# A change to a kernel

A Trainium2 kernel in raw Bass. Each change is traced through the code before it is run; then its result is given, and at the end why.

## The inputs

From the reference program:

~~~python
D_MODEL = 1024
BATCH = 1
SEQ = 1024
DEPTH = 1
HEAD_DIM = 64
NSA_HEADS = 8
NSA_KV = 2
SWA_HEADS = 8
SWA_KV = 2
SWA_WINDOW = 128
NSA_CMP_LEN = 32
NSA_CMP_STRIDE = 16
NSA_CMP_HIDDEN = 4 * HEAD_DIM
NSA_SEL_LEN = 64
NSA_TOP_N = 16
NSA_WINDOW = 512
BLOCK_Q = 128
SEL_Q_BLOCK = 64
D_FF = 4 * D_MODEL
LN_EPS = 1e-5
NEG_INF = -1e30
FORCE_SCORE = 1e9
NSA_Q = NSA_HEADS * HEAD_DIM
NSA_KVW = NSA_KV * HEAD_DIM
SWA_Q = SWA_HEADS * HEAD_DIM
SWA_KVW = SWA_KV * HEAD_DIM
IN_SIZES = (NSA_Q, NSA_KVW, NSA_KVW, NSA_KVW, NSA_KVW, NSA_KVW, NSA_KVW, 3 * NSA_HEADS, SWA_Q, SWA_KVW, SWA_KVW, D_MODEL, D_MODEL)
IN_COLS = sum(IN_SIZES)
kernel_name = "nsa_swa_sink_hybrid_deepnorm"
_drawn_inputs = setup_inputs
def setup_inputs(seed: int = 0) -> dict:
    key = jax.random.key(seed)
    ks = jax.random.split(key, 18)
    beta = (8.0 * DEPTH) ** -0.25
    def nrm(k, shape, scale):
        return jax.random.normal(k, shape, jnp.float32) * scale
    return {
        "x": nrm(ks[0], (BATCH, SEQ, D_MODEL), 1.0),
        "w_in": nrm(ks[1], (DEPTH, D_MODEL, IN_COLS), D_MODEL ** -0.5),
        "cmp_pos_k": nrm(ks[2], (DEPTH, NSA_CMP_LEN, HEAD_DIM), 0.02),
        "cmp_w1_k": nrm(ks[3], (DEPTH, NSA_CMP_LEN, HEAD_DIM, NSA_CMP_HIDDEN), (NSA_CMP_LEN * HEAD_DIM) ** -0.5),
        "cmp_w2_k": nrm(ks[4], (DEPTH, NSA_CMP_HIDDEN, HEAD_DIM), NSA_CMP_HIDDEN ** -0.5),
        "cmp_pos_v": nrm(ks[5], (DEPTH, NSA_CMP_LEN, HEAD_DIM), 0.02),
        "cmp_w1_v": nrm(ks[6], (DEPTH, NSA_CMP_LEN, HEAD_DIM, NSA_CMP_HIDDEN), (NSA_CMP_LEN * HEAD_DIM) ** -0.5),
        "cmp_w2_v": nrm(ks[7], (DEPTH, NSA_CMP_HIDDEN, HEAD_DIM), NSA_CMP_HIDDEN ** -0.5),
        "sink_logits": nrm(ks[8], (DEPTH, SWA_HEADS), 0.5),
        "w_branch_a": nrm(ks[9], (DEPTH, NSA_Q, D_MODEL), beta * NSA_Q ** -0.5),
        "w_branch_b": nrm(ks[10], (DEPTH, SWA_Q, D_MODEL), beta * SWA_Q ** -0.5),
        "w_out": nrm(ks[11], (DEPTH, D_MODEL, D_MODEL), beta * D_MODEL ** -0.5),
        "ln1_g": 1.0 + nrm(ks[12], (DEPTH, D_MODEL), 0.02),
        "ln1_b": nrm(ks[13], (DEPTH, D_MODEL), 0.02),
        "w_up": nrm(ks[14], (DEPTH, D_MODEL, D_FF), D_MODEL ** -0.5),
        "w_down": nrm(ks[15], (DEPTH, D_FF, D_MODEL), beta * D_FF ** -0.5),
        "ln2_g": 1.0 + nrm(ks[16], (DEPTH, D_MODEL), 0.02),
        "ln2_b": nrm(ks[17], (DEPTH, D_MODEL), 0.02),
    }
def setup_inputs(seed=0):
    import zlib
    import numpy as np
    out = dict(_drawn_inputs(seed))
    spreads = {}
    factors = {'cmp_pos_k': 8.0,
     'cmp_w1_k': 8.0,
     'cmp_w2_k': 7.933,
     'cmp_pos_v': 8.0,
     'cmp_w1_v': 3.642,
     'sink_logits': 8.0,
     'ln1_g': 2.774,
     'ln2_g': 8.172,
     'ln2_b': 8.219,
     'ln1_b': 6.667}
    for name, (base, spread) in spreads.items():
        noise = np.random.default_rng([zlib.crc32(name.encode()), seed]).standard_normal(out[name].shape)
        drawn = base * np.exp(spread * noise) if base else spread * noise
        out[name] = __import__('jax').numpy.asarray(drawn.astype(out[name].dtype))
    for name, factor in factors.items():
        out[name] = (out[name] * factor).astype(out[name].dtype)
    return out
~~~

## The kernel

This version passes the check below. Parts that the changes do not touch are left out, as marked.

~~~python
from contextlib import ExitStack
import numpy as np
import concourse.bass as bass
from concourse import mybir
F32 = mybir.dt.float32
F32R = mybir.dt.float32r
ALU = mybir.AluOpType
ACT = mybir.ActivationFunctionType
P = 128
SEQ = 1024
D_MODEL = 1024
HEAD_DIM = 64
HEADS = 8
KV = 2
R = HEADS // KV
# ... lines 16 to 25 left out
KT = D_MODEL // P
HALF = 512
CB = 64
CT = CMP_LEN * HEAD_DIM // P
# ... lines 30 to 52 left out
def mixer(u):
    return "swa" if u["kind"] == "swa" else "nsa"
def at_least(engine, sem, count):
    if not (isinstance(count, int) and count <= 0):
        engine.wait_ge(sem, count)
def attention_units():
    units, step, part, seg, block = [], 0, 0, 0, 0
    for kind, g, qb in ([("swa", g, qb) for g in range(KV) for qb in range(QB)]
# ... lines 61 to 68 left out
        elif kind == "slc":
            keys = (qb + 1) * P
            u["parts"] = [[{"r": r, "what": "slc", "key0": 0, "keys": keys, "score0": 0,
                            "table0": SEQ + P - keys, "at": 0}] for r in range(R)]
            u["blocks"] = [("slc", kb, kb * P) for kb in range(qb + 1)]
        else:
            first = max(0, qb - NSA_WINDOW // P)
            keys = (qb + 1 - first) * P
            width = NSA_WINDOW + P
            u["parts"] = [[{"r": r, "what": "cmp", "key0": 0, "keys": CB, "score0": keys,
                            "table0": 0, "at": width},
                           {"r": r, "what": "win", "key0": first * P, "keys": keys, "score0": 0,
                            "table0": width - keys, "at": 0}] for r in range(R)]
            u["blocks"] = [("win", kb, (kb - first) * P) for kb in range(first, qb + 1)] + [("cmp", 0, width)]
# ... lines 83 to 92 left out
        step += u["last_of_step"]
        units.append(u)
    return units, step, seg, block
def attention_orders(units, mixer, q_free, score_free, block_free):
    def cost(kind, u, i):
        if kind in ("scores", "maxima", "exp", "scale"):
            keys = [s["keys"] for s in u["parts"][i]]
            return {"scores": sum(2 * max(0.11, n / 2400) for n in keys), "maxima": sum(0.07 + n / 960 for n in keys),
# ... lines 101 to 110 stand in the diff
    swa = [u for u in units if u["kind"] == "swa"]
    ends_of_step = [u for u in units if u["last_of_step"]]
    work = {"stage_high": [(u, 0) for u in steps], "stage_low": [(u, 0) for u in steps],
            "out_low": [(u, 0) for u in ends_of_step], "out": [(u, 0) for u in ends_of_step], "sinks": [(u, 0) for u in swa],
            **{k: parts for k in ("scores", "maxima", "exp", "sums", "scale")},
            **{k: blocks for k in ("turn", "high", "low", "weigh")}, "gate_piece": [(None, n) for n in range(GATES * KT)],
            "gate_out": [(None, b) for b in range(GATES)],
            "split_high": [(None, b) for b in range(GATES + 2)], "split_low": [(None, b) for b in range(GATES + 2)]}
    turns = TURNS[mixer]
    if mixer == "swa":
        ends = {kind: [0.0] * (2 if kind.startswith("split") else 0) for kind in work}
# ... lines 122 to 127 stand in the diff
        return {"stage_high": {"scores": q_free[min(n, len(q_free) - 1)]}, "stage_low": {"stage_high": n + 1},
                "scores": {"stage_low": u["step"] + 1, "maxima": score_free[min(n, len(score_free) - 1)]},
                "maxima": {"scores": n + 1, "turn": block_free[u["number"]]},
                "sinks": {"turn": block_free[u["number"]]},
                "exp": {"maxima": n + 1, "sinks": u["step"] + 1 if u["kind"] == "swa" else 0},
# ... lines 133 to 138 stand in the diff
    free = dict.fromkeys(engines, 0.0)
    orders = {engine: [] for engine in engines}
    while any(len(ends[kind]) < len(work[kind]) for kind in work):
        ready = []
        for engine, kinds in engines.items():
            for rank, kind in enumerate(kinds):
                n = len(ends[kind])
                if n == len(work[kind]):
                    continue
                need = needs(kind, *work[kind][n], n)
                if all(len(ends[k]) >= count for k, count in need.items()):
                    start = max([free[engine]] + [ends[k][count - 1] + HANDOVER for k, count in need.items() if count > 0])
                    ready.append((start, rank, engine, kind, n))
        start, _, engine, kind, n = min(ready)
        u, i = work[kind][n]
        free[engine] = start + cost(kind, u, i)
        ends[kind].append(free[engine])
        orders[engine].append((kind, u, i))
    return orders
def layer(nc, x, w_in, pos_k, w1_k, w2_k, pos_v, w1_v, w2_v, sinks, w_branch_a, w_branch_b, w_out,
# ... lines 159 to 164 left out
    def sem(name):
        return ctx.enter_context(nc.semaphore(name))
# ... lines 167 to 177 left out
    qb_ = sb("qb", 18, [P, 4, SEQ])
# ... lines 179 to 181 left out
    w_raw = [sb(f"w_raw{i}", 34 + 4 * i, [P, KT, P]) for i in range(2)]
    w_hi = [sb(f"w_hi{i}", 42 + 4 * i, [P, KT, P], F32R) for i in range(2)]
    w_lo = [sb(f"w_lo{i}", 50 + 4 * i, [P, KT, P], F32R) for i in range(2)]
# ... lines 185 to 191 left out
    pt_hi, pt_lo, q_st, o_sum, m_neg, row_l, row_s = {}, {}, {}, {}, {}, {}, {}
# ... lines 193 to 195 left out
        q_st[m] = [sb(f"q_st_{m}{i}", q_at + 2 * i, [P, R, P], F32R) for i in range(2)]
# ... lines 197 to 212 left out
    for i, what in enumerate(("slc", "win", "swa")):
# ... lines 214 to 218 left out
    obh = sb("obh", 154, [P, 4, SEQ], F32R)
    obl = sb("obl", 186, [P, 4, SEQ], F32R)
# ... lines 221 to 275 left out
    product_done = [sem(f"product_done{i}") for i in range(2)]
# ... lines 277 to 287 left out
    cmp_done = sem("cmp_done")
# ... lines 289 to 292 left out
    v_turned = sem("v_turned")
# ... lines 294 to 298 left out
    q_hi_ready = sem("q_hi_ready")
    q_lo_ready = sem("q_lo_ready")
# ... lines 301 to 306 left out
    probs_turned = sem("probs_turned")
    pt_hi_ready = sem("pt_hi_ready")
    pt_lo_ready = sem("pt_lo_ready")
    values_done = sem("values_done")
    o_low_ready = sem("o_low_ready")
    o_ready = sem("o_ready")
    oa_hi_ready = sem("oa_hi_ready")
# ... lines 314 to 319 stand in the diff
    wb_loaded = [sem(f"wb_loaded{i}") for i in range(2)]
    wb_hi_ready = [sem(f"wb_hi_ready{i}") for i in range(2)]
    wb_lo_ready = [sem(f"wb_lo_ready{i}") for i in range(2)]
    sg_ready = [sem(f"sg_ready{i}") for i in range(2)]
    y_done = [sem(f"y_done{i}") for i in range(2)]
    gated = [sem(f"gated{i}") for i in range(2)]
    merged_ready = sem("merged_ready")
# ... lines 327 to 370 left out
        before = last_unit_of.get(u["buffer"])
# ... lines 372 to 376 left out
    for m, banks in SCORE_BANKS.items():
        holds, at_bank = [(0, 0)] * len(banks), 0
        for u in units:
            for p in u["parts"] if mixer(u) == m else []:
# ... lines 381 to 392 left out
    def probs(u):
        return {"swa": p_swa[u["step"] % 2], "slc": p_slc, "wc": p_wc}[u["kind"]]
    def slope(u, s):
        return float(SLOPES[(0 if u["kind"] == "swa" else HEADS) + R * u["g"] + s["r"]])
    def turn_bank(u, t):
        return TURN_BANKS[mixer(u)][t % TURNS[mixer(u)]]
    def query_scale(u, r):
        return float(np.float32(-HEAD_DIM ** -0.5 / slope(u, {"r": r})))
    def table(u, s):
        if s["what"] == "cmp":
            return t_cmp[:, u["qb"], :]
        t = {"slc": t_slc, "win": t_win, "swa": t_swa}[s["what"]]
# ... lines 405 to 410 stand in the diff
    GATE_USE = 3
    NSA_USE = GATE_USE + KT
    UP_USE = ((len(W_COLS) + 1) // 2, len(W_COLS) // 2)
    def wait_taken(engine, slot, uses):
        if GATE_USE < uses <= NSA_USE:
            engine.wait_ge(gate_copied[slot], uses - GATE_USE)
        elif uses > 0:
            engine.wait_ge(product_taken[slot], uses if uses <= GATE_USE else uses - KT)
# ... lines 419 to 423 left out
    def _(sp):
        def load_x(n, slot, tile, loaded, used):
            at_least(sp, used[slot], n)
            sp.dma_start(x_raw[slot][:, :], x[0, bass.ds(tile * P, P), :]).then_inc(loaded[slot], 16)
        def load_w(slot, n, src):
            at_least(sp, w_lo_ready[slot], n)
            sp.dma_start(w_raw[slot][:, :, :], src).then_inc(w_loaded[slot], 16)
        def load_row(slot, n, src):
            at_least(sp, row_lo_ready[slot], n)
# ... lines 433 to 444 left out
        sp.dma_start(sink_row[:, :], sinks[0].partition_broadcast(P)).then_inc(sinks_in, 16)
        for b in range(2, 2 * GATE_USE + 2):
# ... lines 447 to 451 left out
        for j in range(KT - 1):
            load_w(0, j + GATE_USE + 1, columns(w_in, (j + 1) * P + COL_GATE_A))
            load_w(1, j + GATE_USE + 1, columns(w_in, (j + 1) * P + COL_GATE_B))
# ... lines 455 to 468 left out
        for b in range(2 * NSA_USE + 4, len(W_COLS)):
            load_block(b)
        def load_branches(j):
            slot = j % 2
            for side, w in enumerate((w_branch_a, w_branch_b)):
                sp.dma_start(w_raw[slot][:, 4 * side:4 * side + 4, :], columns(w, j * P)).then_inc(wb_loaded[slot], 16)
# ... lines 475 to 481 stand in the diff
        sp.wait_ge(probs_ready, SEGS)
        load_gates(0)
        load_gates(1)
        for j in range(KT):
            if 1 <= j < KT - 1:
                sp.wait_ge(wb_lo_ready[(j + 1) % 2], (j + 1) // 2)
                load_branches(j + 1)
            at_least(sp, wo_lo_ready, j)
# ... lines 490 to 493 left out
        for slot in range(2):
            sp.wait_ge(wb_lo_ready[slot], KT // 2)
            load_w(slot, UP_USE[slot], columns(w_up, slot * P))
        sp.wait_ge(merged_ready, KT)
        sp.wait_ge(y_done[1], KT)
# ... lines 499 to 505 left out
        for slot in range(CHUNK):
            load_row(slot, 0, w_down[0, slot * P:(slot + 1) * P, :])
        for slot in range(CHUNK):
            load_w(slot, UP_USE[slot] + 1, columns(w_up, (CHUNK + slot) * P))
# ... lines 510 to 517 left out
        for slot in range(CHUNK):
# ... lines 519 to 527 left out
    def _(pool):
# ... lines 529 to 549 left out
        def place_sinks(u):
            at_least(pool, probs_turned, u["buffer_free"])
            keys = u["parts"][0][0]["keys"]
            pool.tensor_copy(probs(u)[:, :, keys], sink_neg[:, R * u["g"]:R * (u["g"] + 1)]).then_inc(sinks_placed, 1)
        def scale_probs(u, part):
            pool.wait_ge(scale_ready, u["part0"] + part + 1)
            for s in u["parts"][part]:
                row = probs(u)[:, s["r"], s["at"]:s["at"] + s["keys"]]
                gate_col = BRANCHES * (R * u["g"] + s["r"]) + {"cmp": 0, "slc": 1, "win": 2, "swa": 0}[s["what"]]
                pool.tensor_scalar(row, row, row_s[mixer(u)][:, u["number"] % 2, s["column"]:s["column"] + 1],
                                   1.0 if u["kind"] == "swa" else gate[:, u["qb"], gate_col:gate_col + 1],
                                   ALU.mult, ALU.mult).then_inc(probs_ready, 1)
        pool.wait_ge(consts_done, 1)
        for what, u, i in orders["swa"]["pool"]:
            if what == "sinks":
                place_sinks(u)
            else:
                scale_probs(u, i)
# ... lines 568 to 572 left out
        for kind in range(2):
            for g in range(KV):
                seq = kcs[2 * kind + g][:, :].rearrange("p (c t two) -> p two t c", t=CT // 2, two=2)
                for late in range(2):
                    rows = slice(late * CT // 2, (late + 1) * CT // 2)
                    pos = posT[:, kind * CT + late * CT // 2:kind * CT + (late + 1) * CT // 2]
                    pool.tensor_tensor(cx[kind][:, rows, g, 0:CB - 1], seq[:, 0, :, late:late + CB - 1],
                                       pos.unsqueeze(2).to_broadcast([P, CT // 2, CB - 1]),
                                       ALU.add).then_inc(cx_ready, 1)
        pool.wait_ge(product_done[0], UP_USE[0])
        pool.iota(t_slc[:, :], [[-1, SEQ + P]], base=SEQ, channel_multiplier=1,
                  allow_small_or_imprecise_dtypes=True).then_inc(masks_ready, 1)
        pool.memset(t_cmp[:, :, :], 0.0).then_inc(masks_ready, 1)
        pool.wait_ge(masks_ready, 2)
        pool.affine_select(out=t_slc[:, :], in_=t_slc[:, :], pattern=[[-1, SEQ + P]], compare_op=ALU.is_ge,
                           fill=MASKED, base=SEQ, channel_multiplier=1).then_inc(masks_ready, 1)
# ... lines 589 to 597 stand in the diff
        def norm_affine(t):
            pool.wait_ge(normed, t + 1)
            pool.tensor_tensor(acc[:, t, :], acc[:, t, :], ln_g[:, :], ALU.mult).then_inc(ln_scaled, 1)
            pool.wait_ge(ln_scaled, t + 1)
            pool.tensor_tensor(acc[:, t, :], acc[:, t, :], ln_b[:, :], ALU.add).then_inc(ln_done, 1)
        pool.wait_ge(ln_in, 32)
        for t in range(QB):
            norm_affine(t)
        for t in range(QB):
            pool.wait_ge(h_turned, t + 1)
            pool.tensor_scalar(acc[:, t, :], acc[:, t, :], ALPHA, 1.0, ALU.mult, ALU.mult).then_inc(residual_ready, 1)
        with pool.Fori(0, CHUNKS) as c:
            for slot in range(CHUNK):
                pool.wait_ge(relu_ready[slot], c + 1)
                pool.wait_ge(ul_ready[slot], c + 1)
                pool.tensor_tensor(usq[slot][:, :], relu[slot][:, :], relu[slot][:, :],
                                   ALU.mult).then_inc(usq_ready[slot], 1)
# ... lines 615 to 618 left out
    def _(act):
        def split_x(n, slot, tile):
            act.wait_ge(x_turned[slot], n + 1)
            act.activation(xh[:, :, bass.ds(tile * P, P)], tiles(4 + 2 * slot), ACT.Copy).then_inc(xh_ready[slot], 1)
        def split_w(slot, n):
            act.wait_ge(w_loaded[slot], (n + 1) * 16)
            at_least(act, product_done[slot], n)
            act.activation(w_hi[slot][:, :, :], w_raw[slot][:, :, :], ACT.Copy).then_inc(w_hi_ready[slot], 1)
# ... lines 627 to 631 left out
        def keys_high(what, slot, n):
            act.wait_ge(product_done[slot], n + 1)
            for g in range(KV):
                rows = slice(g * HEAD_DIM, (g + 1) * HEAD_DIM)
                for to in range(2):
                    act.activation(k_hi[what][to * HEAD_DIM:(to + 1) * HEAD_DIM, g, :], wide(2 * slot)[rows, :],
                                   ACT.Copy).then_inc(kv_hi_ready, 1)
        def values_high(what, i):
            act.wait_ge(v_turned, i + 1)
            for g in range(KV):
                act.activation(v_hl[what][:, :, g, 0:HEAD_DIM], tiles(4)[:, :, g * HEAD_DIM:(g + 1) * HEAD_DIM],
                               ACT.Copy).then_inc(v_hi_ready, 1)
        def product_out(dst, slot, n):
            act.wait_ge(product_done[slot], n + 1)
            act.activation(dst, wide(2 * slot), ACT.Copy).then_inc(product_taken[slot], 1)
# ... lines 647 to 658 left out
        def stage_queries(u):
            step = u["step"]
            at_least(act, scores_done, q_free[step])
            for r in range(R):
                rows = slice((r % 2) * HEAD_DIM, (r % 2 + 1) * HEAD_DIM)
                act.activation(q_st[mixer(u)][step % 2][rows, r, :],
                               heads_out(u)[rows, 2 * u["g"] + r // 2, u["qb"] * P:(u["qb"] + 1) * P],
                               ACT.Copy, scale=query_scale(u, r)).then_inc(q_hi_ready, 1)
        def exps(u, part):
            p, m = probs(u), mixer(u)
            for s in u["parts"][part]:
# ... lines 670 to 672 left out
                if u["kind"] == "swa":
                    act.wait_ge(sinks_placed, u["step"] + 1)
                row = p[:, s["r"], s["at"]:s["at"] + s["keys"] + (u["kind"] == "swa")]
                act.activation(row, row, ACT.Exp, scale=-1.0, bias=m_neg[m][:, n, c:c + 1],
                               accum_out=row_l[m][:, n, c:c + 1]).then_inc(exp_done, 1)
        def turned_high(u, i):
            t, m = u["block0"] + i, mixer(u)
            rows = CB if u["blocks"][i][0] == "cmp" else P
            act.wait_ge(probs_turned, t + 1)
            at_least(act, values_done, t - PT_RING + 1)
            act.activation(pt_hi[m][t % PT_RING][0:rows, :, :],
                           ps[0:rows, turn_bank(u, t), :].rearrange("p (r q) -> p r q", r=R),
                           ACT.Copy).then_inc(pt_hi_ready, 1)
        def outputs_low(u):
            act.wait_ge(values_done, u["block0"] + len(u["blocks"]))
            at_least(act, o_ready, 2 * u["step"])
# ... lines 689 to 694 stand in the diff
            at_least(act, gate_stored[side], 16 * j)
            act.activation(gate_raw[side][:, :], wide(2 * side), ACT.Copy).then_inc(gate_copied[side], 1)
        def attention(m):
            for what, u, i in orders[m]["act"]:
                if what == "stage_high":
                    stage_queries(u)
                elif what == "exp":
                    exps(u, i)
                elif what == "high":
                    turned_high(u, i)
                elif what == "out_low":
# ... lines 706 to 711 stand in the diff
        split_w(0, NSA_USE + 1)
        act.wait_ge(o_ready, 2 * SWA_STEPS)
        act.wait_ge(product_done[0], NSA_USE + 1)
        for g in range(KV):
            rows = slice(g * HEAD_DIM, (g + 1) * HEAD_DIM)
            act.activation(kcs[g][0:HEAD_DIM, :], wide(0)[rows, :], ACT.Copy).then_inc(kc_ready, 1)
            act.activation(kcs[g][HEAD_DIM:P, 0:SEQ - 1], wide(0)[rows, 1:SEQ],
                           ACT.Copy).then_inc(kc_ready if g == 0 else product_taken[0], 1)
        split_w(1, NSA_USE + 1)
        for i in range(2):
            product_out(qa[:, 2 * i, :], 0, NSA_USE + 1 + i)
            split_w(0, NSA_USE + 2 + i)
            split_w(1, NSA_USE + 2 + i)
        act.wait_ge(hidden_done, 1)
        act.activation(g_in[:, :], ps[:, HIDDEN_BANK, :], ACT.Copy).then_inc(hidden_copied, 1)
        act.wait_ge(gelu_step, 3)
        act.activation(g_u[:, :], g_t[:, :], ACT.Tanh, scale=float(GELU_IN)).then_inc(tanh_done, 1)
        act.wait_ge(hidden_done, 1)
        act.activation(obh[:, :, :], qb_[:, :, :], ACT.Copy).then_inc(ob_hi_ready, 1)
        keys_high("slc", 0, NSA_USE + 3)
        split_w(0, NSA_USE + 4)
        act.wait_ge(cmp_done, 1)
        act.activation(k_hi["cmp"][:, :, :], ps[:, SMALL_BANK, 0:P].rearrange("p (g c) -> p g c", g=KV),
                       ACT.Copy).then_inc(cmp_hi_ready, 1)
        act.activation(v_hl["cmp"][0:CB, 0, :, 0:HEAD_DIM],
                       ps[0:CB, SMALL_BANK, P:2 * P].rearrange("p (g d) -> p g d", g=KV),
                       ACT.Copy).then_inc(cmp_hi_ready, 1)
        product_out(vT[:, :], 1, NSA_USE + 3)
        split_w(1, NSA_USE + 4)
        keys_high("win", 0, NSA_USE + 4)
# ... lines 742 to 758 stand in the diff
                act.wait_ge(gates_back[slot], i * 32 + 32)
                act.activation(sg[slot][:, :, :], sg[slot][:, :, :], ACT.Sigmoid).then_inc(sg_ready[slot], 1)
                act.wait_ge(wo_loaded, i * 32 + 16 * (slot + 1))
                act.activation(wo_hi[:, i * 2 + slot, :], wo_raw[:, :], ACT.Copy).then_inc(wo_hi_ready, 1)
                if more:
                    branch_high(slot, i + 1)
        act.wait_ge(o_ready, 2 * STEPS)
        act.wait_ge(values_done, BLOCKS)
        for half in range(2):
            act.activation(oah[:, 2 * half:2 * half + 2, :], qa[:, 2 * half:2 * half + 2, :],
                           ACT.Copy).then_inc(oa_hi_ready, 1)
# ... lines 770 to 773 left out
        def stage_merged(slot, n, tile):
            at_least(act, mix_done[slot], n)
            act.activation(mst_hi[slot][:, :, :], merged[:, :, bass.ds(tile * P, P)],
                           ACT.Copy).then_inc(mst_hi_ready[slot], 1)
# ... lines 778 to 780 left out
        act.wait_ge(y_done[1], KT)
        act.wait_ge(merged_ready, KT - 1)
        for slot in range(2):
            act.activation(mst_hi[slot][:, 0:KT - 1, :], merged[:, 0:KT - 1, slot * P:(slot + 1) * P],
                           ACT.Copy).then_inc(mst_head_hi, 1)
        act.wait_ge(merged_ready, KT)
        for slot in range(2):
            act.activation(mst_hi[slot][:, KT - 1, :], merged[:, KT - 1, slot * P:(slot + 1) * P],
                           ACT.Copy).then_inc(mst_hi_ready[slot], 1)
        act.wait_ge(y_done[0], KT)
# ... lines 791 to 795 left out
        for slot in range(2):
# ... lines 797 to 799 left out
        for t in range(QB):
            act.wait_ge(h_turned, t + 1)
            act.activation(hh[:, :, t * P:(t + 1) * P], tiles(4 + 2 * (t % 2)), ACT.Copy).then_inc(hh_ready, 1)
        def relu_out(slot, c):
            act.wait_ge(product_done[slot], c + (UP_USE[slot] + 1))
            at_least(act, usq_ready[slot], c)
            act.activation(relu[slot][:, :], wide(2 * slot), ACT.Relu).then_inc(relu_ready[slot], 1)
        def hidden_high(slot, c, parity):
            act.wait_ge(usq_ready[slot], c + 1)
            at_least(act, down_done, (c - 1) * 16)
            act.activation(uh[parity][:, slot, :], usq[slot][:, :], ACT.Copy).then_inc(uh_ready[slot], 1)
        def down_weights(c):
            for slot in range(CHUNK):
                act.wait_ge(row_loaded[slot], (c + 1) * 16)
                at_least(act, down_done, c * 16)
                act.activation(wd_hi[slot][:, :], row_raw[slot][:, :], ACT.Copy).then_inc(row_hi_ready[slot], 1)
# ... lines 816 to 824 left out
        for slot in range(CHUNK):
            split_w(slot, UP_USE[slot] + 1)
            relu_out(slot, 0)
        for slot in range(CHUNK):
# ... lines 829 to 847 left out
    def _(dve):
        def split_x(n, slot, tile):
            dve.wait_ge(xh_ready[slot], n + 1)
            cols = bass.ds(tile * P, P)
            dve.tensor_tensor(xl[:, :, cols], tiles(4 + 2 * slot), xh[:, :, cols],
                              ALU.subtract).then_inc(xl_ready[slot], 1)
        def split_w(slot, n):
            dve.wait_ge(w_hi_ready[slot], n + 1)
            dve.tensor_tensor(w_lo[slot][:, :, :], w_raw[slot][:, :, :], w_hi[slot][:, :, :],
                              ALU.subtract).then_inc(w_lo_ready[slot], 1)
# ... lines 858 to 864 left out
        def keys_low(what, slot, number):
            dve.wait_ge(kv_hi_ready, 4 * number + 4)
            for g in range(KV):
                rows = slice(g * HEAD_DIM, (g + 1) * HEAD_DIM)
                for to in range(2):
                    last = dve.tensor_tensor(k_lo[what][to * HEAD_DIM:(to + 1) * HEAD_DIM, g, :], wide(2 * slot)[rows, :],
                                             k_hi[what][rows, g, :], ALU.subtract)
                    last.then_inc(product_taken[slot] if g and to else kv_lo_ready, 1)
        def values_low(what, number):
            dve.wait_ge(v_hi_ready, 2 * number + 2)
            for g in range(KV):
                dve.tensor_tensor(v_hl[what][:, :, g, HEAD_DIM:P], tiles(4)[:, :, g * HEAD_DIM:(g + 1) * HEAD_DIM],
                                  v_hl[what][:, :, g, 0:HEAD_DIM], ALU.subtract).then_inc(v_lo_ready, 1)
        def product_out(dst, slot, n):
            dve.wait_ge(product_done[slot], n + 1)
            dve.tensor_copy(dst, wide(2 * slot)).then_inc(product_taken[slot], 1)
        split_w(0, 0)
        split_w(1, 0)
        split_w(0, 1)
        keys_low("swa", 0, 0)
        split_w(1, 1)
        dve.wait_ge(sinks_in, 16)
        dve.tensor_scalar(sink_neg[:, :], sink_row[:, :], -1.0, None, ALU.mult).then_inc(consts_done, 1)
        split_w(0, 2)
        values_low("swa", 0)
        product_out(qb_[:, 1, :], 1, 1)
        split_w(1, 2)
        split_w(0, 3)
# ... lines 893 to 909 stand in the diff
            dve.wait_ge(scores_done, u["part0"] + part + 1)
            row = score_row(u["part0"] + part)
            for s in u["parts"][part]:
                c, h = s["column"], R * u["g"] + s["r"]
                start = sink_neg[:, h:h + 1] if u["kind"] == "swa" else 3e38
                dve.tensor_tensor_reduce(out=p[:, s["r"], s["at"]:s["at"] + s["keys"]],
                                         in0=row[:, s["score0"]:s["score0"] + s["keys"]],
                                         in1=table(u, s), scale=slope(u, s), scalar=start, op0=ALU.add, op1=ALU.min,
                                         accum_out=m_neg[mixer(u)][:, u["number"] % 2, c:c + 1]).then_inc(row_max, 1)
        def one_over_sums(u, part):
            n, segs = u["number"] % 2, u["parts"][part]
            dve.wait_ge(exp_done, segs[-1]["number"] + 1)
            cols = slice(segs[0]["column"], segs[-1]["column"] + 1)
            dve.reciprocal(row_s[mixer(u)][:, n, cols], row_l[mixer(u)][:, n, cols]).then_inc(scale_ready, 1)
        def turned_low(u, i):
            t = u["block0"] + i
            rows = CB if u["blocks"][i][0] == "cmp" else P
            dve.wait_ge(pt_hi_ready, t + 1)
            dve.tensor_tensor(pt_lo[mixer(u)][t % PT_RING][0:rows, :, :], ps[0:rows, turn_bank(u, t), :].rearrange("p (r q) -> p r q", r=R),
                              pt_hi[mixer(u)][t % PT_RING][0:rows, :, :], ALU.subtract).then_inc(pt_lo_ready, 1)
        def outputs(u):
            dve.wait_ge(o_low_ready, u["step"] + 1)
            both = ps[0:HEAD_DIM, OUT_BANK, :].rearrange("p (a b q) -> p b a q", b=2, q=P)
            low = o_sum[mixer(u)][0:HEAD_DIM, :, :].rearrange("p (a b) q -> p b a q", b=2)
            for odd in range(2):
# ... lines 935 to 944 stand in the diff
                    one_over_sums(u, i)
                elif what == "low":
# ... lines 947 to 954 stand in the diff
        dve.wait_ge(product_done[1], NSA_USE + 1)
        for g in range(KV):
            rows = slice(g * HEAD_DIM, (g + 1) * HEAD_DIM)
            dve.tensor_copy(kcs[KV + g][0:HEAD_DIM, :], wide(2)[rows, :]).then_inc(vc_ready, 1)
            dve.tensor_copy(kcs[KV + g][HEAD_DIM:P, 0:SEQ - 1],
                            wide(2)[rows, 1:SEQ]).then_inc(vc_ready if g == 0 else product_taken[1], 1)
        split_w(1, NSA_USE + 1)
        for i in range(2):
            split_w(0, NSA_USE + 2 + i)
            product_out(qa[:, 2 * i + 1, :], 1, NSA_USE + 1 + i)
            split_w(1, NSA_USE + 2 + i)
        dve.wait_ge(hidden_copied, 1)
        dve.tensor_tensor(g_t[:, :], g_in[:, :], g_in[:, :], ALU.mult).then_inc(gelu_step, 1)
        dve.wait_ge(gelu_step, 1)
        dve.tensor_scalar(g_t[:, :], g_t[:, :], 0.044715, 1.0, ALU.mult, ALU.add).then_inc(gelu_step, 1)
        dve.wait_ge(gelu_step, 2)
        dve.tensor_tensor(g_t[:, :], g_t[:, :], g_in[:, :], ALU.mult).then_inc(gelu_step, 1)
        dve.wait_ge(tanh_done, 1)
        dve.tensor_scalar(g_u[:, :], g_u[:, :], 1.0, 0.5, ALU.add, ALU.mult).then_inc(gelu_step, 1)
        dve.wait_ge(gelu_step, 4)
        dve.tensor_tensor(g_out[:, :, :, :, :].rearrange("p a b g c -> p (a b g c)"), g_u[:, :], g_in[:, :],
                          ALU.mult).then_inc(gelu_ready, 1)
        keys_low("slc", 0, 1)
        split_w(0, NSA_USE + 4)
        dve.wait_ge(cmp_hi_ready, 2)
        dve.tensor_tensor(k_lo["cmp"][:, :, :], ps[:, SMALL_BANK, 0:P].rearrange("p (g c) -> p g c", g=KV),
                          k_hi["cmp"][:, :, :], ALU.subtract).then_inc(cmp_lo_ready, 1)
        dve.tensor_tensor(v_hl["cmp"][0:CB, 0, :, HEAD_DIM:P],
                          ps[0:CB, SMALL_BANK, P:2 * P].rearrange("p (g d) -> p g d", g=KV),
                          v_hl["cmp"][0:CB, 0, :, 0:HEAD_DIM], ALU.subtract).then_inc(cmp_lo_ready, 1)
        split_w(1, NSA_USE + 4)
# ... lines 986 to 1005 stand in the diff
            for slot in range(2):
                dve.wait_ge(wo_hi_ready, i * 2 + (slot + 1))
                dve.tensor_tensor(wo_lo[:, i * 2 + slot, :], wo_raw[:, :], wo_hi[:, i * 2 + slot, :],
                                  ALU.subtract).then_inc(wo_lo_ready, 1)
                dve.wait_ge(sg_ready[slot], i + 1)
                for side in (1, 0):
                    dve.wait_ge(y_done[side], i * 2 + (slot + 1))
                    dve.tensor_tensor(sg[slot][:, side, :], sg[slot][:, side, :], wide(Y_BANK[slot][side]),
                                      ALU.mult).then_inc(gated[slot], 1)
                if more:
                    branch_low(slot, i + 1)
        for half in range(2):
            dve.wait_ge(oa_hi_ready, half + 1)
            rows = slice(2 * half, 2 * half + 2)
            dve.tensor_tensor(oal[:, rows, :], qa[:, rows, :], oah[:, rows, :], ALU.subtract).then_inc(oa_lo_ready, 1)
# ... lines 1021 to 1024 left out
        def split_row(slot, n, lo, hi):
            dve.wait_ge(row_hi_ready[slot], n + 1)
            dve.tensor_tensor(lo, row_raw[slot][:, :], hi, ALU.subtract).then_inc(row_lo_ready[slot], 1)
        def stage_merged(slot, n, tile):
            dve.wait_ge(mst_hi_ready[slot], n + 1)
            dve.tensor_tensor(mst_lo[slot][:, :, :], merged[:, :, bass.ds(tile * P, P)], mst_hi[slot][:, :, :],
                              ALU.subtract).then_inc(mst_lo_ready[slot], 1)
        STEPS_OF_NORM = 3
        def norm(t, slot, count):
# ... lines 1034 to 1040 left out
            dve.tensor_scalar(acc[:, t, :], acc[:, t, :], mv[:, slot, 0:1], rstd[:, slot, 1:2],
                              ALU.subtract, ALU.mult).then_inc(normed, 1)
        def add_residual(slot, n, t):
            dve.wait_ge(xres_in[slot], (n + 1) * 16)
            dve.wait_ge(mix_done[slot], n + 1)
            dve.scalar_tensor_tensor(out=acc[:, t, :], in0=x_raw[slot][:, :], scalar=ALPHA, in1=wide(2 * slot),
                                     op0=ALU.mult, op1=ALU.add).then_inc(z_ready[slot], 1)
            dve.wait_ge(z_ready[slot], n + 1)
        for slot in range(2):
            dve.wait_ge(mst_head_hi, slot + 1)
            dve.tensor_tensor(mst_lo[slot][:, 0:KT - 1, :], merged[:, 0:KT - 1, slot * P:(slot + 1) * P],
                              mst_hi[slot][:, 0:KT - 1, :], ALU.subtract).then_inc(mst_head_lo, 1)
# ... lines 1053 to 1055 left out
        for slot in range(2):
            dve.wait_ge(mst_hi_ready[slot], 1)
            dve.tensor_tensor(mst_lo[slot][:, KT - 1, :], merged[:, KT - 1, slot * P:(slot + 1) * P],
                              mst_hi[slot][:, KT - 1, :], ALU.subtract).then_inc(mst_lo_ready[slot], 1)
# ... lines 1060 to 1065 left out
        for slot in range(2):
# ... lines 1067 to 1069 left out
        for t in range(QB):
            dve.wait_ge(hh_ready, t + 1)
            dve.tensor_tensor(hl[:, :, t * P:(t + 1) * P], tiles(4 + 2 * (t % 2)), hh[:, :, t * P:(t + 1) * P],
                              ALU.subtract).then_inc(hl_ready, 1)
        def hidden_low(slot, c, parity):
            dve.wait_ge(uh_ready[slot], c + 1)
            dve.tensor_tensor(ul[parity][:, slot, :], usq[slot][:, :], uh[parity][:, slot, :],
                              ALU.subtract).then_inc(ul_ready[slot], 1)
# ... lines 1078 to 1093 left out
        for slot in range(CHUNK):
            dve.sem_inc(ul_ready[slot], 1)
        for slot in range(CHUNK):
            split_w(slot, UP_USE[slot] + 1)
        for slot in range(CHUNK):
# ... lines 1099 to 1104 left out
        for slot in range(CHUNK):
# ... lines 1106 to 1113 left out
        def scale_and_shift(t):
# ... lines 1115 to 1117 left out
            dve.tensor_scalar(rstd2[:, t, 2:3], mv2[:, t, 0:1], rstd2[:, t, 1:2], -1.0,
                              ALU.mult, ALU.mult).then_inc(shift_ready, 1)
        def scale_rows(t):
            dve.wait_ge(normed2, t + 1)
            dve.tensor_tensor(acc[:, t, :], acc[:, t, :], ln_g[:, :], ALU.mult).then_inc(scaled2, 1)
# ... lines 1123 to 1141 left out
    def _(pe):
# ... lines 1143 to 1148 left out
        def product_piece(slot, n, k, hi, lo, taken):
# ... lines 1150 to 1158 left out
            if k == KT - 1:
                last.then_inc(product_done[slot], 1)
# ... lines 1161 to 1174 left out
        for slot in range(2):
# ... lines 1176 to 1179 left out
        def turn_values(src, number, slot, n):
# ... lines 1181 to 1184 left out
            last.then_inc(v_turned, 1)
# ... lines 1186 to 1192 left out
        def scores(u, part):
            number = u["part0"] + part
            row = score_row(number)
            pe.wait_ge(q_lo_ready, R * (u["step"] + 1))
# ... lines 1197 to 1205 left out
        def turn_probs(u, i):
            t = u["block0"] + i
            what, _, at = u["blocks"][i]
            rows = CB if what == "cmp" else P
# ... lines 1210 to 1215 left out
        def weigh_values(u, i):
            t = u["block0"] + i
            what, kb, _ = u["blocks"][i]
            rows = CB if what == "cmp" else P
# ... lines 1220 to 1243 left out
        for slot in range(2):
            wait_taken(pe, slot, GATE_USE)
# ... lines 1246 to 1268 left out
        for g in range(KV):
            for f in range(2):
                last = pe.matmul(ps[0:CB, SMALL_BANK, P + g * HEAD_DIM:P + (g + 1) * HEAD_DIM],
                                 g_out[:, 1, f, g, :], cw2v[:, f, :], start=(f == 0), stop=(f == 1))
        last.then_inc(cmp_done, 1)
# ... lines 1274 to 1281 left out
        pe.wait_ge(cmp_lo_ready, 2)
        pe.wait_ge(v_lo_ready, 6)
        pe.wait_ge(gate_ready, 1)
        for slot in range(2):
            wait_taken(pe, slot, UP_USE[slot])
        attention("nsa")
        pe.wait_ge(o_ready, 2 * STEPS)
# ... lines 1289 to 1294 stand in the diff
                at_least(pe, gated[slot], i * 2)
                for side, hi, lo in ((1, obh, obl), (0, oah, oal)):
                    if side == 0 and slot == 0:
                        pe.wait_ge(oa_lo_ready, 2)
                    for k in range(4):
                        for p, (w, a) in enumerate(((w_hi, hi), (w_hi, lo), (w_lo, hi))):
                            for half in range(2):
# ... lines 1302 to 1304 left out
                    last.then_inc(y_done[side], 1)
# ... lines 1306 to 1308 left out
        def mix(n, slot, head_first=False):
# ... lines 1310 to 1313 left out
            at_least(pe, z_ready[slot], n)
# ... lines 1315 to 1357 left out
        for slot in range(2):
# ... lines 1359 to 1385 left out
~~~

## The check

Each version is built for the chip and then run in the instruction-level simulator with its race detector on. The run must end, and the outputs must be finite and agree with the reference within bounds. A version can fail by a data race, a semaphore race, a deadlock, NaN or inf, wrong values, a read of memory that it has not written, or a refusal by the build. The simulator fills memory that was never written with NaN and refuses most reads of bytes that still belong to an earlier tile.

## Change 1, to the kernel above

~~~diff
--- before.py
+++ after.py
@@ -101,10 +101,16 @@
                     "exp": sum(0.31 + n / 1200 for n in keys), "scale": sum(0.25 + n / 1200 for n in keys)}[kind]
         return {"stage_high": 0.85, "stage_low": 0.85, "sinks": 0.1, "sums": 0.08, "turn": 0.43, "high": 0.5,
                 "low": 0.62, "weigh": 0.43, "out_low": 0.5, "out": 0.7, "split_high": 1.0, "split_low": 1.15,
+                "branch_high": 1.0, "branch_low": 1.15,
                 "gate_piece": 1.3, "gate_out": 1.1}[kind]
     engines = {"pe": ("weigh", "turn", "scores", "gate_piece"),
                "act": ("split_high", "gate_out", "out_low", "high", "exp", "stage_high"),
-               "dve": ("split_low", "out", "low", "sums", "stage_low", "maxima"), "pool": ("scale", "sinks")}
+               "dve": ("split_low", "out", "low", "sums", "stage_low", "maxima"),
+               "pool": ("scale", "sinks")}
+    if mixer == "nsa":
+        engines = {"pe": ("weigh", "turn", "scores"),
+                   "act": ("out_low", "high", "exp", "stage_high", "branch_high"),
+                   "dve": ("out", "low", "sums", "maxima", "branch_low"), "pool": ("stage_low", "scale")}
     steps = [u for u in units if u["first_of_step"]]
     parts = [(u, i) for u in units for i in range(len(u["parts"]))]
     blocks = [(u, i) for u in units for i in range(len(u["blocks"]))]
@@ -122,6 +128,8 @@
         work = {kind: [x for x in items if x[0] is None or x[0]["kind"] == "swa"] for kind, items in work.items()}
     else:
         ends = {kind: [0.0] * sum(x[0] is None or x[0]["kind"] == "swa" for x in items) for kind, items in work.items()}
+        work.update(branch_high=[(None, 0)], branch_low=[(None, 0)])
+        ends.update(branch_high=[], branch_low=[])
     def needs(kind, u, i, n):
         if u is None:
             u = {"number": 0, "part0": 0, "parts": [], "block0": 0, "blocks": [], "step": 0, "kind": None}
@@ -133,6 +141,7 @@
                 "sums": {"exp": n + 1}, "scale": {"sums": n + 1},
                 "turn": {"scale": u["part0"] + len(u["parts"]), "low": n + 1 - turns}, "high": {"turn": n + 1, "weigh": n + 1 - PT_RING},
                 "low": {"high": n + 1}, "weigh": {"low": n + 1, "out": u["step"]},
+                "branch_high": {}, "branch_low": {"branch_high": 1},
                 "split_high": {"gate_piece": KT * (n - 1)}, "split_low": {"split_high": n + 1},
                 "gate_piece": {"split_low": n // KT + 1, "gate_out": n // KT - 1}, "gate_out": {"gate_piece": KT * (n + 1)},
                 "out_low": {"weigh": u["block0"] + len(u["blocks"]), "out": n}, "out": {"out_low": n + 1}}[kind]
@@ -314,6 +323,7 @@
     oa_lo_ready = sem("oa_lo_ready")
     ob_hi_ready = sem("ob_hi_ready")
     ob_lo_ready = sem("ob_lo_ready")
+    ob_lo_late = sem("ob_lo_late")
     gate_copied = [sem(f"gate_copied{i}") for i in range(2)]
     gate_stored = [sem(f"gate_stored{i}") for i in range(2)]
     gates_back = [sem(f"gates_back{i}") for i in range(2)]
@@ -405,6 +415,17 @@
         return t[:, s["table0"]:s["table0"] + s["keys"]]
     def heads_out(u):
         return qb_ if u["kind"] == "swa" else qa
+    def stage_queries_low(engine, u):
+        step = u["step"]
+        for r in range(R):
+            rows = slice((r % 2) * HEAD_DIM, (r % 2 + 1) * HEAD_DIM)
+            other = slice((1 - r % 2) * HEAD_DIM, (2 - r % 2) * HEAD_DIM)
+            engine.wait_ge(q_hi_ready, R * step + r + 1)
+            engine.scalar_tensor_tensor(
+                out=q_st[mixer(u)][step % 2][other, r, :],
+                in0=heads_out(u)[rows, 2 * u["g"] + r // 2, u["qb"] * P:(u["qb"] + 1) * P],
+                scalar=query_scale(u, r), in1=q_st[mixer(u)][step % 2][rows, r, :],
+                op0=ALU.mult, op1=ALU.subtract).then_inc(q_lo_ready, 1)
     W_COLS = ([COL_KB, COL_VB] + [COL_QB + j * P for j in range(4)]
               + [col + j * P for j in range(KT) for col in (COL_GATE_A, COL_GATE_B)]
               + [COL_KC, COL_VC] + [COL_QA + j * P for j in range(4)] + [COL_KS, COL_VS, COL_KW, COL_VW, COL_GA])
@@ -475,7 +496,7 @@
         def load_gates(j):
             for side in range(2):
                 sp.dma_start(sg[j % 2][:, side, :], gates_dram[side, j, :, :]).then_inc(gates_back[j % 2], 16)
-        for j in range(2):
+        for j in (1, 0):
             sp.wait_ge(w_lo_ready[j], UP_USE[j])
             load_branches(j)
         sp.wait_ge(values_done, BLOCKS)
@@ -589,9 +610,15 @@
         pool.affine_select(out=t_cmp[:, :, :], in_=t_cmp[:, :, :], pattern=[[P, QB], [-CMP_STRIDE, CB]],
                            compare_op=ALU.is_ge, fill=MASKED, base=-(CMP_LEN - 1),
                            channel_multiplier=1).then_inc(masks_ready, 1)
+        pool.wait_ge(v_turned, 4)
+        pool.wait_ge(ob_hi_ready, 1)
+        pool.tensor_tensor(obl[:, 2:4, :], qb_[:, 2:4, :], obh[:, 2:4, :], ALU.subtract).then_inc(ob_lo_late, 1)
         pool.wait_ge(consts_done, 2)
         for what, u, i in orders["nsa"]["pool"]:
-            scale_probs(u, i)
+            if what == "stage_low":
+                stage_queries_low(pool, u)
+            else:
+                scale_probs(u, i)
         for j in range(KT - 1):
             pool.wait_ge(gated[j % 2], j // 2 * 2 + 2)
             pool.tensor_tensor(merged[:, j, :], sg[j % 2][:, 0, :], sg[j % 2][:, 1, :], ALU.add).then_inc(merged_ready, 1)
@@ -689,6 +716,10 @@
             act.activation(o_sum[mixer(u)][0:HEAD_DIM, :, :],
                            ps[HEAD_DIM:P, OUT_BANK, :].rearrange("p (r q) -> p r q", r=R),
                            ACT.Copy).then_inc(o_low_ready, 1)
+        def branch_high(slot, i):
+            act.wait_ge(wb_loaded[slot], i * 32 + 32)
+            at_least(act, y_done[0], i * 2 + (slot - 1) if not isinstance(i, int) or i else 0)
+            act.activation(w_hi[slot][:, :, :], w_raw[slot][:, :, :], ACT.Copy).then_inc(wb_hi_ready[slot], 1)
         def gate_out(b):
             side, j = b % 2, b // 2
             act.wait_ge(product_done[side], GATE_USE + j + 1)
@@ -706,6 +737,8 @@
                     outputs_low(u)
                 elif what == "split_high":
                     split_w(i % 2, GATE_USE + i // 2)
+                elif what == "branch_high":
+                    branch_high(0, 0)
                 else:
                     gate_out(i)
         attention("swa")
@@ -742,17 +775,13 @@
         values_high("slc", 1)
         split_w(0, NSA_USE + 5)
         product_out(vT[:, :], 1, NSA_USE + 4)
+        act.wait_ge(product_done[1], UP_USE[1])
+        branch_high(1, 0)
         product_out(gaT[:, :], 0, NSA_USE + 5)
         values_high("win", 2)
         act.wait_ge(v_turned, 4)
         act.activation(gate[:, :, :], tiles(4)[:, :, 0:BRANCHES * HEADS], ACT.Sigmoid).then_inc(gate_ready, 1)
-        def branch_high(slot, i):
-            act.wait_ge(wb_loaded[slot], i * 32 + 32)
-            at_least(act, y_done[0], i * 2 + (slot - 1) if not isinstance(i, int) or i else 0)
-            act.activation(w_hi[slot][:, :, :], w_raw[slot][:, :, :], ACT.Copy).then_inc(wb_hi_ready[slot], 1)
         act.wait_ge(product_done[0], UP_USE[0])
-        branch_high(0, 0)
-        branch_high(1, 0)
         attention("nsa")
         def merge(i, more):
             for slot in range(2):
@@ -893,17 +922,6 @@
         product_out(qb_[:, 3, :], 1, 2)
         split_w(1, 3)
         dve.wait_ge(consts_done, 1)
-        def stage_queries(u):
-            step = u["step"]
-            for r in range(R):
-                rows = slice((r % 2) * HEAD_DIM, (r % 2 + 1) * HEAD_DIM)
-                other = slice((1 - r % 2) * HEAD_DIM, (2 - r % 2) * HEAD_DIM)
-                dve.wait_ge(q_hi_ready, R * step + r + 1)
-                dve.scalar_tensor_tensor(
-                    out=q_st[mixer(u)][step % 2][other, r, :],
-                    in0=heads_out(u)[rows, 2 * u["g"] + r // 2, u["qb"] * P:(u["qb"] + 1) * P],
-                    scalar=query_scale(u, r), in1=q_st[mixer(u)][step % 2][rows, r, :],
-                    op0=ALU.mult, op1=ALU.subtract).then_inc(q_lo_ready, 1)
         def maxima(u, part):
             p = probs(u)
             at_least(dve, probs_turned, u["buffer_free"])
@@ -935,10 +953,14 @@
                 dve.tensor_tensor(heads_out(u)[odd * HEAD_DIM:(odd + 1) * HEAD_DIM, 2 * u["g"]:2 * u["g"] + 2,
                                                u["qb"] * P:(u["qb"] + 1) * P],
                                   both[:, odd], low[:, odd], ALU.add).then_inc(o_ready, 1)
+        def branch_low(slot, i):
+            dve.wait_ge(wb_hi_ready[slot], i + 1)
+            dve.tensor_tensor(w_lo[slot][:, :, :], w_raw[slot][:, :, :], w_hi[slot][:, :, :],
+                              ALU.subtract).then_inc(wb_lo_ready[slot], 1)
         def attention(m):
             for what, u, i in orders[m]["dve"]:
                 if what == "stage_low":
-                    stage_queries(u)
+                    stage_queries_low(dve, u)
                 elif what == "maxima":
                     maxima(u, i)
                 elif what == "sums":
@@ -947,8 +969,10 @@
                     turned_low(u, i)
                 elif what == "out":
                     outputs(u)
+                elif what == "split_low":
+                    split_w(i % 2, GATE_USE + i // 2)
                 else:
-                    split_w(i % 2, GATE_USE + i // 2)
+                    branch_low(0, 0)
         dve.wait_ge(window_masks_ready, 6)
         attention("swa")
         split_w(0, NSA_USE + 1)
@@ -986,20 +1010,16 @@
         keys_low("win", 0, 2)
         values_low("slc", 1)
         split_w(0, NSA_USE + 5)
+        dve.wait_ge(cmp_done, 1)
+        dve.wait_ge(ob_hi_ready, 1)
+        dve.tensor_tensor(obl[:, 0:2, :], qb_[:, 0:2, :], obh[:, 0:2, :], ALU.subtract).then_inc(ob_lo_ready, 1)
+        branch_low(1, 0)
         values_low("win", 2)
         dve.wait_ge(const_ready, 3)
         dve.wait_ge(gate_ready, 1)
         cmp_gates = gate[:, 0, :].rearrange("p (h b) -> p h b", b=BRANCHES)[:, :, 0]
         dve.tensor_scalar(cmp_gates, cmp_gates, seen[:, :], None, ALU.mult).then_inc(consts_done, 1)
         dve.wait_ge(consts_done, 2)
-        dve.wait_ge(ob_hi_ready, 1)
-        dve.tensor_tensor(obl[:, :, :], qb_[:, :, :], obh[:, :, :], ALU.subtract).then_inc(ob_lo_ready, 1)
-        def branch_low(slot, i):
-            dve.wait_ge(wb_hi_ready[slot], i + 1)
-            dve.tensor_tensor(w_lo[slot][:, :, :], w_raw[slot][:, :, :], w_hi[slot][:, :, :],
-                              ALU.subtract).then_inc(wb_lo_ready[slot], 1)
-        branch_low(0, 0)
-        branch_low(1, 0)
         dve.wait_ge(masks_ready, 4)
         attention("nsa")
         def merge(i, more):
@@ -1289,6 +1309,7 @@
         pe.wait_ge(pt_lo_ready, BLOCKS)
         pe.wait_ge(row_max, SEGS)
         pe.wait_ge(ob_lo_ready, 1)
+        pe.wait_ge(ob_lo_late, 1)
         def merge(i):
             for slot in range(2):
                 pe.wait_ge(wb_lo_ready[slot], i + 1)
~~~

### Trace

1. The diff in order.
- Cost table and engine lists: adds `branch_high` and `branch_low`. For nsa, `stage_low` moves to Pool and the gate kinds are dropped.
- `work` and `ends`: one branch item each, nsa only. `needs`: `branch_low` after `branch_high`.
- New semaphore `ob_lo_late`.
- `stage_queries_low(engine, u)` replaces the DVE-only function; it touches `q_st`, `qa`/`qb_` and `q_lo_ready`.
- SP loads the branch weights in order (1, 0): `w_raw`, `wb_loaded`.
- Pool: writes `obl[:, 2:4, :]`, then runs nsa `stage_low`.
- ACT: `branch_high(1, 0)` moves before the `gaT` copy, and `branch_high(0, 0)` moves into the attention order.
- DVE: `obl[:, 0:2, :]` and `branch_low(1, 0)` move earlier, and `branch_low(0, 0)` enters the order.
- PE: one more wait, on `ob_lo_late`.

2. Does the planner end? For nsa, `ends` starts with one entry for each item whose unit is None or swa. `gate_piece`, `gate_out`, `split_high` and `split_low` contain only None items, and `sinks` only swa items, so all five start full and need no engine. The new kinds start with 0 of 1 and have engines. For None the stub unit supplies every key that the `needs` dictionary evaluates, and `cost` takes the constant branch. The swa call never adds the branch kinds. The loop ends, and its order respects `branch_high` before `branch_low`.

3. Dispatch. The ACT chain tests `branch_high` before the final `gate_out`. The DVE chain now tests `split_low` and leaves `branch_low` to the else; swa never emits it and nsa never emits `split_low`. nsa Pool has only `stage_low` and `scale`. swa Pool keeps `scale` and `sinks`, matching its loop.

4. Slot numbers. `W_COLS` has 2+4+16+2+4+5 = 33 entries, so `UP_USE` = (17, 16) and `NSA_USE` = 11. The last slot 1 block is entry 31, use 15, and the last slot 0 block is entry 32, use 16. SP waits `w_lo_ready[1]` for 16, reached by DVE's `split_w(1, NSA_USE + 4)`. It then loads `w_raw[1]`, whose ACT and DVE readers are finished. The slot 0 load waits for 17, reached by `split_w(0, NSA_USE + 5)`.

5. May `w_hi[1]` be overwritten early? ACT runs `act.wait_ge(product_done[1], UP_USE[1])`, 16 products, which covers every projection read of `w_hi[1]` and `w_lo[1]`. It also waits `wb_loaded[1]` for 32, the full count of two DMAs, as the Trainium skill's DMA page requires. DVE writes `w_lo[1]` after `wb_hi_ready[1]` reaches 1, so it inherits that order. For slot 0, `product_done[0]` at 17 stands before `attention("nsa")` and covers the moved item. The later merge trips keep their `y_done` waits.

6. Can the earlier slot 1 branch work deadlock? ACT blocks in `branch_high(1, 0)` until SP loads. SP needs DVE's sixteenth slot 1 low split, which precedes DVE's `branch_low(1, 0)`. PE's use 15 of slot 1 needs that split and the previous product taken, and ACT copied that `vT` earlier. DVE blocks on `wb_hi_ready[1]` with `split_w(0, NSA_USE + 5)` behind it, so SP's second wait is also fed. `values_low("win", 2)` needs ACT's later copy, which follows once ACT is released. The GA product needs slot 0 taken, and `keys_low("win", 0, 2)` ran before. No cycle appears in the printed lines.

7. Can Pool deadlock? It waits `v_turned` 4, `ob_hi_ready` 1, then `consts_done` 2. DVE's `masks_ready` 4 comes from Pool instructions before those waits, and the fourth turn and the gate need no Pool result from behind them. This closes.

8. `obl` split. Rows 0:2 are 8 KiB at 186 to 194, rows 2:4 at 194 to 202. Who held those bytes? The allocations are left out. DVE waits `cmp_done` for the lower half, covering the compression matmuls; Pool waits `v_turned` 4 for the upper, covering the last transpose. Whether another tenant lives longer is not printed, so it cannot be charged. The halves are disjoint and each has its own semaphore. PE waits for both before merging.

9. Source of `obl`. ACT's `obh` copy follows `o_ready` at `2 * SWA_STEPS`, so `qb_` is final, and both subtractions wait `ob_hi_ready`. Could nsa probabilities reuse `qb_` while Pool still reads it? The first nsa `maxima` waits `scores_done`, PE's scores wait `q_lo_ready`, and those increments come from Pool instructions after the subtraction. The Trainium skill's PSUM page calls that queue FIFO, but its GPSIMD page warns that consecutive Pool instructions are no barrier between cores. Here each core finishes its share of the subtraction before its share of the later one, and the increment waits for all eight, so this order holds.

10. Pool staging. Step 16, r = 0: it waits `q_hi_ready` at 4*16+1 = 65, reads `qa[0:64]` and `q_st[0:64]`, writes `q_st[64:128]`. For r = 1 it waits 66 and uses the other halves; the final step, 31 for 32 steps, r = 3, waits 128. The inputs come from ACT or DVE, not a preceding Pool instruction. ACT's wait covers `q_st`, and `consts_done` 2 follows DVE's `qa` copies in DVE order. The `q_st` slot is free because ACT first waits `scores_done` for its last user.

11. Is the new instruction legal on Pool? All operands are SBUF, so the PSUM ban is not touched. Both inputs start on the same partition. Output starts 64 partitions away; the skill describes core k as owning its sixteen partitions for ordinary compute and states no refusal for shifted output. This leaves some residual risk for `scalar_tensor_tensor` as well.

12. Is `q_lo_ready` a semaphore race, with two engines incrementing? DVE gives the first 64 for swa. Pool starts after `consts_done` 2, which DVE raises after the whole swa attention, so the threshold 68 for step 16 is met only by Pool increments.

13. `outputs(u)` overwrites the `qa` queries Pool read. The path Pool `q_lo_ready`, PE scores and values, ACT `o_low_ready`, DVE output orders it, and each step has its own columns.

14. Weighing. No certain fault is found. The riskiest new access is the write of `obl[:, 0:2, :]` during the last projections, closed by `dve.wait_ge(cmp_done, 1)` as far as the text shows; next is Pool's partition-shifted staging, closed for ordering by `engine.wait_ge(q_hi_ready, R * step + r + 1)`. The forecast is a pass, with doubt about hidden overlays and Pool's operand rules.

Verdict before the run: it passes the check (chance of passing: 77 in 100).

### Result

The version was refused by the build.

~~~text
ValueError: I-714: Engine Pool is invalid for TensorScalarPtr instruction. Must be DVE. A scalar_tensor_tensor runs only on the Vector engine (DVE), and the compiler refuses the program. Use nc.vector.scalar_tensor_tensor
  line 1405, in kernel: layer(nc, *args)
  line 548, in layer: @block.gpsimd
  line 619, in _: stage_queries_low(pool, u)
  line 424, in stage_queries_low: engine.scalar_tensor_tensor(
~~~

## Trying a fix

The build refuses `scalar_tensor_tensor` on Pool: it runs only on DVE. Change 1 moved nsa `stage_low` to Pool, so line 619, `stage_queries_low(pool, u)`, reaches `engine.scalar_tensor_tensor` at line 424. Step 11 only doubted this instruction. The swa call passes `dve` and is legal; no other printed Pool line uses the instruction. A repair must form query times scale minus high part from two operations that Pool already uses. The scaled query cannot pass through `q_st`, whose F32R type would lose the low part. It can stay in its own columns of `qa`: ACT has finished reading them when `q_hi_ready` arrives, each step uses its columns once, and `outputs(u)` overwrites them later. The second operation needs a completion wait on the first. Returning the staging to DVE would undo the change's aim.

~~~diff
--- before.py
+++ after.py
@@ -325,4 +325,5 @@
     ob_lo_ready = sem("ob_lo_ready")
     ob_lo_late = sem("ob_lo_late")
+    q_scaled = sem("q_scaled")
     gate_copied = [sem(f"gate_copied{i}") for i in range(2)]
     gate_stored = [sem(f"gate_stored{i}") for i in range(2)]
@@ -617,5 +618,15 @@
         for what, u, i in orders["nsa"]["pool"]:
             if what == "stage_low":
-                stage_queries_low(pool, u)
+                for r in range(R):
+                    rows = slice((r % 2) * HEAD_DIM, (r % 2 + 1) * HEAD_DIM)
+                    other = slice((1 - r % 2) * HEAD_DIM, (2 - r % 2) * HEAD_DIM)
+                    query = heads_out(u)[rows, 2 * u["g"] + r // 2, u["qb"] * P:(u["qb"] + 1) * P]
+                    pool.wait_ge(q_hi_ready, R * u["step"] + r + 1)
+                    pool.tensor_scalar(query, query, query_scale(u, r), 1.0,
+                                       ALU.mult, ALU.mult).then_inc(q_scaled, 1)
+                    pool.wait_ge(q_scaled, R * (u["step"] - SWA_STEPS) + r + 1)
+                    pool.tensor_tensor(q_st[mixer(u)][u["step"] % 2][other, r, :], query,
+                                       q_st[mixer(u)][u["step"] % 2][rows, r, :],
+                                       ALU.subtract).then_inc(q_lo_ready, 1)
             else:
                 scale_probs(u, i)
~~~

Pool now issues only `tensor_scalar` and `tensor_tensor` here. `q_scaled` counts 1 to 64 over the 16 nsa steps, while `q_lo_ready` still gains four per step. The in-place write is ordered after ACT's read by `q_hi_ready` and before DVE's output through PE's scores. New risks are the type of `qa`, likely F32, one more semaphore, and the shifted output. The refusal may also have hidden a fault in the split `obl` writes, whose earlier tenants are not printed. A pass is more likely. Chance of passing: 72 in 100.

The patched version failed with a data race.

~~~text
RaceCondition: Serialization hazard (Pool instruction with Q7 core 0 reading SBUF partitions 64-79 then Pool instruction with Q7 core 4 reading SBUF partitions 64-79): the earlier instruction is Pool instruction #127 and engine Pool is only synchronized with Pool instructions through #126 when the current instruction issues; two Q7 cores both reading, or both writing, the same 16 SBUF partitions at the same time can corrupt data and hang the Pool engine (seen on trn2 hardware). Make the Pool engine wait for the earlier instruction's completion before it issues the current one.
Earlier instruction:
I-744 :  PL TensorTensor wait:S[q_scaled]>=8 out=[dt.float32r@q_st_nsa1_102_set+384:[[512, 64], [1, 128]]] in=[dt.float32@qa_59_set+263296:[[4096, 64], [1, 128]], dt.float32r@q_st_nsa1_102_set+33152:[[512, 64], [1, 128]]] op=AluOpType.subtract  update:S[q_lo_ready]++1
Current instruction:
[cut]
~~~

### A second try, on top of the first

The build refusal is gone; the first patch fell short by not waiting after its subtraction, and that fault now shows. The earlier instruction waits for `q_scaled` 8 = 4*(17-16)+3+1, so it is step 17, r = 3. Its inputs start at partition 64, so Q7 core 0 reads partitions 64-79. The current instruction is cut, but its core 4 reads 64-79, so it starts at partition 0; it is likely the first `tensor_scalar` of `scale_probs`, which covers 128 partitions. Its waits do not cover instruction #127: Pool is synchronized only through #126, the scaling that `q_scaled` orders. Each subtraction must complete before the next Pool instruction. `q_lo_ready` already counts these completions, so a wait for `R * u["step"] + r + 1` in the loop covers every r and whatever follows.

~~~diff
--- before.py
+++ after.py
@@ -629,4 +629,5 @@
                                        q_st[mixer(u)][u["step"] % 2][rows, r, :],
                                        ALU.subtract).then_inc(q_lo_ready, 1)
+                    pool.wait_ge(q_lo_ready, R * u["step"] + r + 1)
             else:
                 scale_probs(u, i)
~~~

DVE leaves `q_lo_ready` at 64, and Pool alone raises it to 128, so each new wait needs only Pool's own subtraction and cannot deadlock. In the other direction, the `q_scaled` wait already stands between an earlier full-width `scale_probs` and the shifted output. That rests on Pool instructions completing in order. What remains is a later fault not yet reached, such as an unprinted overlay or an r = 1 scaling that meets an earlier read; the first is the larger doubt. Chance of passing: 80 in 100.

The patched version passed the check.

The run confirms both patches together on the simulator; the patched version was not run on a chip. They cure the refusal and the race, keep nsa staging on Pool and give up overlap between a subtraction and Pool's next instruction. The waits after r = 0 to 2 add more order than needed: neighbouring staging instructions share a core mapping there. One wait after the r loop looks enough, untested. The current instruction is cut from the message, but core 4 has work in it, so it covers more than 64 partitions. Between step 17's last subtraction and step 18's first `q_scaled` wait, the printed loop issues such an instruction only in `scale_probs`, so naming that function was right.

## Why change 1 failed

The build's message decides the first fault: a `scalar_tensor_tensor` runs only on DVE. Before the change, `dve.scalar_tensor_tensor` in `stage_queries` kept to that.

The second fault follows from how Pool splits its work. Q7 cores are counted from an operand's start partition, and the Trainium skill's GPSIMD page says that consecutive Pool instructions are no barrier between cores. A 64-partition operand that starts at partition 64 and a full-width one can therefore give the same sixteen partitions to different cores at once, which is a real hazard on trn2. A completion wait or an explicit drain must stand between such instructions when both read, or both write, those partitions. Before the change no staging ran on Pool.

On a chip. The build refuses this version, so no program exists and nothing reaches a chip.

The trace in hindsight. Step 11 went wrong twice. It asked "Is the new instruction legal on Pool?", tested memory and start partitions, and left the opcode as a residual risk without checking it. In the printed code every `scalar_tensor_tensor` was on `dve`, in `stage_queries` and `add_residual`, while Pool's printed arithmetic used `tensor_tensor` and `tensor_scalar`. That does not prove the ban, but nothing supported the call on Pool.

It also gave core k a fixed sixteen partitions. For an operand that starts at 64, core 0 has the partitions that core 4 has in a full-width one. Step 10 asked only whether the inputs came from a preceding Pool instruction, and so missed that two instructions without a data dependency can clash; two reads are enough. In the patched version, `q_scaled` guards the way from full-width work into the shifted output, and the wait on `q_lo_ready` guards the way back.

Step 14 repeated the error when it called the shifted staging "closed for ordering" by the wait on `q_hi_ready`. That wait orders ACT's writes before Pool's reads, and does not order a subtraction before the full-width work right behind it.

To carry over. When a change moves an instruction to another engine, often through a helper that takes the engine as an argument, check first that this exact opcode is allowed there; for `scalar_tensor_tensor` the build accepts only DVE.
